# A change to a kernel

A Trainium2 kernel in raw Bass. Each change is traced through the code before it is run; then its result is given, and at the end why.

## The inputs

From the reference program:

~~~python
D_MODEL = 1024
BATCH = 1
SEQ = 512
DEPTH = 1
D_MIX = D_MODEL
ATTN_WIDTH = D_MIX // 2
HEAD_DIM = 64
N_HEADS = ATTN_WIDTH // HEAD_DIM
CONV_WIDTH = D_MIX - ATTN_WIDTH
CONV_GROUPS = CONV_WIDTH // HEAD_DIM
CONV_K = 31
D_IN = 3 * ATTN_WIDTH + N_HEADS + 2 * CONV_WIDTH
D_FF = int(math.ceil((8 * D_MODEL / 3) / 256) * 256)
Q_BLOCK = 128
N_MOD = 6
EPS = 1e-6
DEPTH_2 = 2
N_A_LAYERS = DEPTH_2 // 2
N_B_LAYERS = DEPTH_2 - N_A_LAYERS
M_EXPAND = 2
M_D_INNER = M_EXPAND * D_MODEL
M_HEADDIM = 64
M_HEADS = M_D_INNER // M_HEADDIM
M_GROUPS = 4
M_D_STATE = 128
M_D_CONV = 4
M_CHUNK = 128
M_CONV_DIM = M_D_INNER + 2 * M_GROUPS * M_D_STATE
M_IN_DIM = 2 * M_D_INNER + 2 * M_GROUPS * M_D_STATE + M_HEADS
SB_HEAD_DIM = 64
SB_HEADS = D_MODEL // SB_HEAD_DIM
SB_WIDTH = SB_HEADS * SB_HEAD_DIM
SB_BLOCK = 128
_drawn_inputs = setup_inputs
def setup_inputs(seed=0):
    out = dict(first_inputs(seed))
    for name, value in second_inputs(seed + 1).items():
        if name != "x":
            out[name + "_2"] = value
    return out
def setup_inputs(seed=0):
    import zlib
    import numpy as np
    out = dict(_drawn_inputs(seed))
    spreads = {}
    factors = {'conv_b': 8.0,
     'conv_ln_g': 3.706,
     'conv_ln_b': 8.0,
     'mix_pre_g': 2.847,
     'mix_post_g': 3.576,
     'ffn_pre_g': 2.721,
     'ffn_post_g': 4.053,
     'ada_b': 3.491,
     'ada_b_2': 4.789,
     'norm_g_2': 2.669,
     'm_conv_b_2': 8.0,
     'm_d_2': 11.914,
     'm_norm_g_2': 4.145,
     'kv_ada_b_2': 8.0,
     'kv_norm_g_2': 8.0}
    for name, (base, spread) in spreads.items():
        noise = np.random.default_rng([zlib.crc32(name.encode()), seed]).standard_normal(out[name].shape)
        drawn = base * np.exp(spread * noise) if base else spread * noise
        out[name] = __import__('jax').numpy.asarray(drawn.astype(out[name].dtype))
    for name, factor in factors.items():
        out[name] = (out[name] * factor).astype(out[name].dtype)
    return out
~~~

## The kernel

This version passes the check below. Parts that the changes do not touch are left out, as marked.

~~~python
from contextlib import ExitStack
import numpy as np
import concourse.bass as bass
from concourse import mybir
F32 = mybir.dt.float32
F32R = mybir.dt.float32r
ALU = mybir.AluOpType
ACT = mybir.ActivationFunctionType
AX = mybir.AxisListType
P = 128
S = 512
TB = S // P
D = 1024
KT = D // P
# ... lines 15 to 34 left out
FIRST = {}
# ... lines 36 to 39 left out
COUNT = dict(SEGS)
# ... lines 41 to 45 left out
ADA_FIRST = 10
# ... lines 47 to 56 left out
CST = dict(ident=0, upper=1, neg_after=2, neg_from=3, ones=4)
# ... lines 58 to 70 left out
def build(nc, x_in, panels, ada, vecs, cst, w_f, w_dt, x_kept, ac_rows, out):
    ctx = ExitStack()
    with ctx:
        def sem(name):
            return ctx.enter_context(nc.semaphore(name))
        def sbuf(scope, name, shape, dt=F32):
            return scope.enter_context(nc.sbuf_tensor(name, shape, dt))
# ... lines 78 to 94 left out
        eps = sbuf(ctx, "eps", [P, 1])
        exact = sbuf(ctx, "exact", [P, 4, P], F32R)
        ps = ctx.enter_context(nc.psum_tensor("ps", [P, 8, S], F32))
        MODB = 4
        ident = consts[:, CST["ident"], :]
        ones = consts[:, CST["ones"], :]
# ... lines 101 to 117 left out
        acc_ready = sem("acc_ready")
        mod_done = sem("mod_done")
# ... lines 120 to 125 left out
        mod_read = sem("mod_read")
# ... lines 127 to 131 left out
        def load_ada(e, c, i):
            if c >= ADA_OWN + 2:
                e.wait_ge(acc_ready, at(c - 1, i))
# ... lines 135 to 141 left out
        def split_lo(e, c, i):
            e.wait_ge(hi_split, at(c + 1, i))
            e.tensor_tensor(wlo[:, c % 2, :, :], raw[:, c % 2, :, :], whi[:, c % 2, :, :].bitcast(F32),
                            ALU.subtract).then_inc(lo_split, 1)
        def ada_reduce(e, c, i, sums=None):
# ... lines 147 to 151 left out
            for width, before, done in ((4, ada_mul, ada_add), (2, ada_add, ada_add2), (1, ada_add2, acc_ready)):
                e.wait_ge(before, at(c + 1 - ADA_POOL, i))
                if width == 1 and sums is None:
                    e.wait_ge(mod_done, at(c - 1, i))
# ... lines 156 to 158 left out
        def ada_columns(e, c, i):
            e.wait_ge(acc_ready, at(c + 1, i))
# ... lines 161 to 164 left out
            mm.then_inc(mod_done, 1)
        def ada_direct(e, c):
# ... lines 167 to 172 left out
            mm.then_inc(mod_done, 1)
            e.sem_inc(acc_ready, 1)
        def read_mod(e, a0, a1, bank=MODB):
            e.wait_ge(mod_done, a1)
            lo, hi = 2 * a0, 2 * a1
            e.tensor_tensor(mod[:, lo:hi], ps[:, bank, lo:hi], v("ada_b")[:, lo:hi], ALU.add).then_inc(mod_read, 1)
        PASSES = ((whi, 0), (whi, 1), (wlo, 0))
        def in_panel(e, c, qc, i, src, by_token):
            e.wait_ge(lo_split, at(c + 1, i))
            e.wait_ge(pair_free[qc % 2], qc // 2 + 1 + i)
            for b in range(TB if by_token else 2):
                for k in range(KT):
                    for n, (w, part) in enumerate(PASSES):
                        flags = dict(start=(k == 0 and n == 0), stop=(k == KT - 1 and n == 2))
# ... lines 187 to 194 left out
        def stream(e, name, *, load=False, hi=False, lo=False, keep_last=0):
            c0, n = FIRST[name], COUNT[name]
            def step(i, u):
                if load:
                    load_panel(e, c0 + u + 4, i)
                if hi:
                    split_hi(e, c0 + u + 2, i)
                if lo:
                    split_lo(e, c0 + u + 2, i)
            ahead = 4 if load else 2
            whole = min(n, NPAN - ahead - c0)
            if whole == n:
                pairs(e, n - keep_last, step)
            else:
                for k in range(whole):
                    step(k // 2, k % 2)
        nsem = {k: sem(k) for k in ("bank_done", "kept", "sq_ready", "ss_used", "std_ready", "rs_ready", "spread", "scaled",
                                    "x_new0", "x_new1", "h0_ready", "hi_ready", "lo_ready", "coef_ready", "out_ready",
# ... lines 213 to 219 stand in the diff
            for name, n in used.items():
                done[name] += n
            return lambda name, count: (nsem[name], base[name] + count)
# ... lines 223 to 245 stand in the diff
            def bank_written(e, j):
                if j < KT - 1:
                    e.wait_ge(*no("bank_done", j + 1))
                else:
                    e.wait_ge(panels_used, last + 1)
            def on_pe(pe, part):
                for j, b in enumerate(ORDER):
# ... lines 253 to 275 stand in the diff
                    if j >= 3:
                        act.wait_ge(*no("ss_used", j - 2))
                    act.activation(sq[:, j % 3, :], ps[:, k, :], ACT.Square).then_inc(N["sq_ready"], 1)
                token_std(act, no, 0, ORDER[0])
                split_hi(act, last + 2, 0)
                for j, k in enumerate(ORDER):
                    act.wait_ge(*no(f"x_new{j % 2}", j // 2 + 1))
                    if j >= 1:
# ... lines 284 to 293 stand in the diff
                dve.wait_ge(*no("kept", KT))
                dve.wait_ge(*no("spread", 1))
                for j, k in enumerate(ORDER):
                    dve.tensor_tensor(y[:, k, :], y[:, k, :], ps[:, ORDER[0], :], ALU.mult).then_inc(N["scaled"], 1)
# ... lines 298 to 307 stand in the diff
            def on_pool(pool):
                for j in range(0, KT, 2):
# ... lines 310 to 316 stand in the diff
            def coefs(dve):
                dve.scalar_tensor_tensor(out=coef[:, slot, :], in0=m(sc), scalar=1.0, in1=gain, op0=ALU.add,
                                         op1=ALU.mult).then_inc(N["coef_ready"], 1)
            def on_dve(dve, k0=0, k1=KT):
                if k0 == 0:
                    dve.wait_ge(*no("coef_ready", 1))
                def lo(k):
                    dve.wait_ge(*no("hi_ready", k + 1))
                    dve.scalar_tensor_tensor(out=tlo[:, k, :], in0=h0[:, k % 2, :], scalar=m(sh)[:, k:k + 1],
                                             in1=thi[:, k, :].bitcast(F32), op0=ALU.add,
                                             op1=ALU.subtract).then_inc(N["lo_ready"], 1)
                for k in range(k0, k1):
                    if k >= 2:
                        dve.wait_ge(*no("lo_ready", k - 1))
                    dve.scalar_tensor_tensor(out=h0[:, k % 2, :], in0=x[:, k, :], scalar=coef[:, slot, k:k + 1], in1=rs,
                                             op0=ALU.mult, op1=ALU.mult).then_inc(N["h0_ready"], 1)
                    if k > k0:
                        lo(k - 1)
                lo(k1 - 1)
            def on_act(act, k0=0, k1=KT):
                for k in range(k0, k1):
                    act.wait_ge(*no("h0_ready", k + 1))
                    act.activation(thi[:, k, :], h0[:, k % 2, :], ACT.Identity,
                                   bias=m(sh)[:, k:k + 1]).then_inc(N["hi_ready"], 1)
            def on_pe(pe, c, qc):
                pe.wait_ge(pair_free[qc % 2], qc // 2 + 1)
                pe.wait_ge(lo_split, c + 1)
                for k in range(KT):
                    pe.wait_ge(*no("lo_ready", k + 1))
                    for b in range(2):
                        for n, (w, part) in enumerate(PASSES):
                            mm = pe.matmul(ps[:, 2 * (qc % 2) + b, :], w[:, c % 2, 2 * k + b, :],
                                           (thi, tlo)[part][:, k, :], start=(k == 0 and n == 0),
                                           stop=(k == KT - 1 and n == 2), skip_group_check=True)
                mm.then_inc(panels_used, 1)
            def all_low(e):
                e.wait_ge(*no("lo_ready", KT))
            return dict(coefs=coefs, dve=on_dve, act=on_act, pe=on_pe, all_low=all_low)
        read_counts = {(0, ADA_FIRST): 1, (10, 12): 2, (12, 20): 3, (20, 41): 4, (41, 54): 5, (54, 56): 6}
# ... lines 356 to 402 left out
        with ExitStack() as seg:
            first = sbuf(seg, "first", [P, ADA_OWN, KT, 256])
            xsq = sbuf(seg, "xsq", [P, 3, S])
# ... lines 406 to 419 left out
            with nc.Block() as block:
# ... lines 421 to 438 left out
                def _(act):
# ... lines 440 to 444 left out
                    for k in range(KT):
                        if k >= 3:
                            act.wait_ge(xss, k - 2)
                        act.activation(xsq[:, k % 3, :], x[:, k, :], ACT.Square).then_inc(xsq_ready, 1)
                    act.wait_ge(xss, KT)
                    act.wait_ge(pair_free[0], 1)
                    act.activation(rs0[:], ps[:, 0, :], ACT.Sqrt, bias=eps[:, 0:1], scale=1.0 / D).then_inc(x_std, 1)
# ... lines 452 to 463 left out
                def _(dve):
                    dve.memset(eps[:], EPS).then_inc(pair_free[0], 1)
                    dve.memset(coef[:], 0.0).then_inc(pair_free[1], 1)
                    dve.sem_inc(acc_ready, ADA_OWN)
# ... lines 468 to 470 left out
                    for c in range(ADA_FIRST):
                        if c == 3:
                            dve.wait_ge(x_std, 1)
                            dve.reciprocal(rs0[:], rs0[:]).then_inc(x_rs, 1)
                        src = landing(c)
                        counted = first_acc if c < ADA_OWN else acc_ready
                        if c % 2 in slot_user:
                            dve.wait_ge(mod_done, slot_user[c % 2] + 1)
# ... lines 479 to 502 left out
                def _(pe):
                    pe.wait_ge(ada_chain, 1)
                    pe.wait_ge(setup, 32)
                    for c in range(ADA_OWN):
# ... lines 507 to 515 left out
                        mm.then_inc(mod_done, 1)
# ... lines 517 to 519 left out
            with nc.Block() as block:
# ... lines 521 to 527 left out
                def _(dve):
                    read_mod(dve, 0, ADA_FIRST)
                    dve.wait_ge(mod_read, read_counts[(0, ADA_FIRST)])
                    head["coefs"](dve)
                    head["dve"](dve)
        with ExitStack() as kept:
            macc = sbuf(kept, "macc", [P, 8, 256])
            with ExitStack() as seg:
# ... lines 536 to 564 left out
                a0, w0 = ADA_FIRST, FIRST["wo"]
# ... lines 566 to 594 left out
                post1 = post_norm("mix_post", "g1", y1, room[:, 0:3, :], w0 + 3, late=(12, 20, lambda a: macc[:, a - 12, :]))
                pre1 = pre_norm(v("ffn_pre"), "sc2", "sh2", hhi, hlo, room[:, 3:5, :], ps[:, ORDER[1], :])
                with nc.Block() as block:
                    @block.sync
                    def _(sp):
# ... lines 600 to 602 left out
                        for kind, j in ((one[0], int(one[1:])) for one in order):
                            if kind == "a":
                                if j < 14:
                                    sp.wait_ge(mod_done, j - 1)
# ... lines 607 to 612 left out
                    def _(pool):
                        pool.tensor_tensor(sel[:], ident[:, 0:H1], ident[:, 32:32 + H1], ALU.add).then_inc(A["sel"], 1)
# ... lines 615 to 623 left out
                    def _(pe):
# ... lines 625 to 714 left out
                        def mean():
                            pe.wait_ge(A["tap"], len(TAPS))
                            pe.wait_ge(mod_read, read_counts[(10, 12)])
# ... lines 718 to 720 left out
                        def variance():
                            pe.wait_ge(A["centred"], CT)
                            for j in range(CT):
                                pe.wait_ge(A["sq"], j + 1)
# ... lines 725 to 727 left out
                        for n in range(NU + 3):
# ... lines 729 to 736 left out
                            if n in (13, 14):
                                if n == 13:
                                    pe.wait_ge(lo_split, w0 + 1)
# ... lines 740 to 769 left out
                        for r in range(1, 3):
                            pe.wait_ge(lo_split, w0 + r + 1)
# ... lines 772 to 777 left out
                        pe.wait_ge(lo_split, w0 + 4)
# ... lines 779 to 782 left out
                    def _(act):
                        for s in range(DENSE):
                            pair = s % 2
                            bank = ps[:, 2 * pair:2 * pair + 2, :]
# ... lines 787 to 789 left out
                            elif s == 4:
                                act.activation(qhi[:, 0:2, :], bank, ACT.Copy, scale=scale).then_inc(A["qkhi"], 1)
                            elif s == 5:
                                act.activation(khi[:, 0:2, :], bank, ACT.Copy).then_inc(A["qkhi"], 1)
# ... lines 794 to 832 left out
                        for n in range(NU + 4):
                            if n >= 7 and n % 4 == 3:
                                out_hi((n - 7) // 4)
                            if n < NU:
# ... lines 837 to 840 left out
                                for e in range(2):
                                    ins = act.activation(pm[:, n % 3, e, 0:nk], ps[:, 2 + e, 0:nk], ACT.Exp,
                                                         bias=nmx[:, 2 * n + e:2 * n + e + 1],
# ... lines 844 to 847 left out
                            if n in (16, 17):
                                for j in (2 * n - 32, 2 * n - 31):
                                    act.wait_ge(A["centred"], j + 1)
                                    act.activation(lsq[:, j, :], cv[:, j, :], ACT.Square).then_inc(A["sq"], 1)
# ... lines 852 to 856 left out
                        act.activation(lrs[:], ps[:, 4, :], ACT.Sqrt, bias=eps[:, 0:1], scale=1.0 / AW).then_inc(A["std"], 1)
                        split_hi(act, w0 + 2, 0)
                        act.wait_ge(panels_used, 10)
                        for j in range(CT):
                            act.wait_ge(A["scaled"], j + 1)
                            act.activation(lsq[:, j, :], cv[:, j, :], ACT.Silu, bias=v("ln_b", j)).then_inc(A["silu"], 1)
# ... lines 863 to 870 left out
                    def _(dve):
# ... lines 872 to 876 left out
                        for s in range(DENSE):
                            pair = s % 2
                            bank = ps[:, 2 * pair:2 * pair + 2, :]
# ... lines 880 to 898 left out
                            if s == 4:
# ... lines 900 to 909 left out
                                dve.tensor_tensor_scan(ncum, ones[0:H1, 0:1].to_broadcast([H1, S]), nlf, 0.0,
# ... lines 911 to 918 left out
                        def take_half(H):
# ... lines 920 to 929 left out
                            if b == 1:
                                split_lo(dve, c + 2, 0)
# ... lines 932 to 935 left out
                        for n in range(NU + 4):
# ... lines 937 to 942 left out
                            if 1 <= n <= NU:
                                dve.wait_ge(A["exp"], n)
                                dve.reciprocal(rinv[:, 2 * n - 2:2 * n], rsum[:, 2 * n - 2:2 * n]).then_inc(A["rinv"], 1)
                            if n in HALF_AT:
# ... lines 947 to 952 stand in the diff
                            if n == NU:
                                dve.wait_ge(A["mean"], 1)
                                for j in range(CT):
# ... lines 956 to 960 left out
                        dve.reciprocal(lrs[:], lrs[:]).then_inc(A["rstd"], 1)
# ... lines 962 to 964 left out
                                                     op0=ALU.mult, op1=ALU.mult).then_inc(A["scaled"], 1)
                        split_lo(dve, w0 + 2, 0)
                        for j in range(CT):
# ... lines 968 to 975 stand in the diff
                        dve.wait_ge(mod_read, read_counts[(12, 20)])
                        pre1["coefs"](dve)
                        pre1["dve"](dve)
        with ExitStack() as kept:
            macc2 = sbuf(kept, "macc2", [P, 9, 256])
            fg = sbuf(kept, "fg", [P, 2, S])
            def sums(a):
                if a < 50:
                    return macc2[:, a - 41, :]
                return fg[:, (a - 50) // 2, (a % 2) * 256:(a % 2) * 256 + 256]
            with ExitStack() as seg:
# ... lines 987 to 992 left out
                c0, q0, a0 = FIRST["ffn_in"], 10, 20
                parts = [(0, ADA_C2 - a0), (ADA_C2 - a0, FT - 1)]
                with nc.Block() as block:
                    @block.sync
                    def _(sp):
                        pairs(sp, FT - 1, lambda i, r: (load_panel(sp, c0 + r + 4, i), load_ada(sp, a0 + r + 2, i)))
                        load_panel(sp, c0 + 5, (FT - 2) // 2)
                    @block.gpsimd
                    def _(pool):
                        for lo, hi in parts:
                            pairs(pool, hi - lo, lambda i, r, lo=lo: ada_reduce(pool, a0 + lo + r, i))
# ... lines 1004 to 1012 left out
                    def _(dve):
                        def step(i, r):
# ... lines 1015 to 1025 left out
                            split_lo(dve, c0 + r + 2, i)
                        pairs(dve, FT, step)
                        read_mod(dve, 20, 41)
                    @block.tensor
                    def _(pe):
                        pairs(pe, FT - 1, lambda i, r: (in_panel(pe, c0 + 1 + r, q0 + 1 + r, i, (hhi, hlo), False),
                                                        ada_columns(pe, a0 + r, i)))
                c0 = FIRST["ffn_out"]
                last = c0 + COUNT["ffn_out"] - 1
                post2 = post_norm("ffn_post", "g2", y_place[:, 0:KT, :], y_place[:, 8:11, :], last, late=(41, 54, sums))
                pre2 = pre_norm(v("norm2", 0, KT), "msc", "msh", hhi, hlo, y_place[:, 11:13, :],
                                ps[:, ORDER[1], :])
                with nc.Block() as block:
# ... lines 1039 to 1049 left out
                    def _(pool):
                        for a in range(41, 54):
                            ada_reduce(pool, a, 0, sums(a))
                        post2["pool"](pool)
                    @block.scalar
                    def _(act):
                        act.activation(warm[:], ones[:, 0:1], ACT.Sqrt)
                        stream(act, "ffn_out", hi=True, keep_last=1)
                        post2["act"](act)
# ... lines 1059 to 1065 stand in the diff
                    @block.tensor
                    def _(pe):
                        def panel(c, i, k):
                            pe.wait_ge(lo_split, at(c + 1, i))
# ... lines 1070 to 1073 left out
                        def product(c, i, kt, b, k2):
                            for j, (w, part) in enumerate(PASSES):
                                src = (fhi, flo)[part]
                                mm = pe.matmul(ps[:, b, :], w[:, c % 2, k2 * 8 + b, :],
                                               src[:, kt, :] if isinstance(i, int) else src[:, bass.ds(kt + i * 4, 1), :],
                                               start=kt == 0 and j == 0, stop=kt == FT - 1 and j == 2,
                                               skip_group_check=True)
# ... lines 1081 to 1085 left out
                        panel(last - 1, 0, FT - 4)
                        pe.wait_ge(lo_split, last + 1)
                        post2["pe"](pe, lambda b: [product(last, 0, FT - 2 + k2, b, k2) for k2 in range(2)][1])
                        pre2["pe"](pe, FIRST["xbc"], 32)
        with ExitStack() as seg:
# ... lines 1091 to 1100 left out
            G = {k: sem("g_" + k) for k in ("z", "gated", "sq", "ss", "std", "rs", "scaled", "hi", "lo")}
            c0, q0 = FIRST["xbc"], 32
            with ExitStack() as tmp:
# ... lines 1104 to 1112 left out
                with nc.Block() as block:
# ... lines 1114 to 1123 left out
                    def _(act):
                        act.activation(aneg[:, 0:1], v("a_log"), ACT.Exp).then_inc(dt_seq, 1)
                        def step(i, r):
                            pair = (q0 + r) % 2
                            act.wait_ge(panels_used, at(c0 + r + 1, i))
                            for b in range(2):
# ... lines 1130 to 1132 left out
                                act.activation(xbc[:, bass.ds(t, 1), :], ps[:, 2 * pair + b, :], ACT.Identity,
                                               bias=vec[:, bass.ds(bc, 1)],
# ... lines 1135 to 1212 left out
            def norm_part(dve, g):
                dve.wait_ge(G["std"], g + 1)
                dve.reciprocal(state[:, g, :], state[:, g, :]).then_inc(G["rs"], 1)
# ... lines 1216 to 1220 left out
            def lo_part(dve, g):
                for t in range(4 * g, 4 * g + 4):
                    hi, lo = hi_lo(t)
                    dve.wait_ge(G["hi"], t + 1)
                    dve.tensor_tensor(lo, xbc[:, t, :], hi.bitcast(F32), ALU.subtract).then_inc(G["lo"], 1)
# ... lines 1226 to 1229 left out
            with ExitStack() as tmp:
# ... lines 1231 to 1248 left out
                xsq = seg_t[:].rearrange("p a h t -> p a (h t)")
# ... lines 1250 to 1253 left out
                with nc.Block() as block:
                    @block.sync
                    def _(sp):
                        sp.wait_ge(rows_stored, 16 * TB)
                        sp.wait_ge(x_stored, 16)
                        for n in range(NN):
# ... lines 1260 to 1264 left out
                            sp.dma_start(bc[:, n % 2, :, :],
                                         ac_rows[b * HB:(b + 1) * HB, c * P:(c + 1) * P].unsqueeze(0)
                                         .to_broadcast([P, HB, P])).then_inc(M[f"bc{n % 2}"], 16)
# ... lines 1268 to 1273 left out
                    def _(pe):
# ... lines 1275 to 1291 left out
                        def squares(g):
                            if g >= 2:
                                pe.wait_ge(G["std"], g - 1)
                            for t in range(4 * g, 4 * g + 4):
                                pe.wait_ge(G["sq"], t + 1)
# ... lines 1297 to 1363 left out
                        def m_panel(k):
# ... lines 1365 to 1370 left out
                            for j in range(4):
                                parts = hi_lo(4 * g + j)
                                if half == 0:
                                    pe.wait_ge(G["lo"], 4 * g + j + 1)
# ... lines 1375 to 1377 left out
                        def m_part(k, j, f):
                            half, g = divmod(k, MG)
                            for n, (wt, part) in enumerate(PASSES):
                                mm = pe.matmul(ps[:, 4 * half + f, :], wt[:, (cm + k) % 2, 4 * j + f, :],
                                               hi_lo(4 * g + j)[part], start=(g == 0 and j == 0 and n == 0),
                                               stop=(g == MG - 1 and j == 3 and n == 2), skip_group_check=True)
# ... lines 1384 to 1386 left out
                        for k in range(2 * MG - 1):
                            m_panel(k)
                            for t in {4: (0, 1), 5: (2, 3)}.get(k, ()):
                                token_sums(pe, no, 0, t, xsq, 0)
                        k = 2 * MG - 1
                        pe.wait_ge(lo_split, cm + k + 1)
                        for f in range(4):
# ... lines 1394 to 1403 stand in the diff
                        act.wait_ge(M["cols_c"], 3)
                        act.wait_ge(M["wend0"], 1)
                        act.activation(dend[:], dend[:], ACT.Exp).then_inc(M["ends"], 1)
# ... lines 1407 to 1420 left out
                        def group_squares(g):
                            for t in range(4 * g, 4 * g + 4):
# ... lines 1423 to 1425 left out
                                act.activation(gsq[:, t % 4, :], xbc[:, t, :], ACT.Square).then_inc(G["sq"], 1)
                        def x_square(act, t):
# ... lines 1428 to 1430 left out
                            act.activation(xsq[:, t % 2, :], x[:, t, :], ACT.Square).then_inc(nsem["sq_ready"], 1)
                        def group_std(g):
                            act.wait_ge(G["ss"], 4 * g + 4)
                            act.activation(state[:, g, :], ps[:, 4 + g % 2, :], ACT.Sqrt, bias=eps[:, 0:1],
# ... lines 1435 to 1497 left out
                    def _(dve):
# ... lines 1499 to 1504 left out
                        def difference(n):
# ... lines 1506 to 1515 left out
                            if c:
                                dve.wait_ge(M["grow"], n + 1 - NB)
                                dve.tensor_tensor(ce[:, n % 2, :, :], ce[:, n % 2, :, :],
                                                  xbc[:, MT + MG + b // 2, c * P:(c + 1) * P].unsqueeze(1)
                                                  .to_broadcast([P, HB, P]), ALU.mult).then_inc(M["ce"], 1)
# ... lines 1521 to 1585 left out
                        def x_step(t):
# ... lines 1587 to 1592 left out
                            dve.scalar_tensor_tensor(out=x[:, t, :], in0=ps[:, t, :], scalar=m("mg")[:, t:t + 1],
                                                     in1=x[:, t, :], op0=ALU.mult,
                                                     op1=ALU.add).then_inc(nsem["x_new1"], 1)
# ... lines 1596 to 1603 left out
        with ExitStack() as seg:
# ... lines 1605 to 1624 left out
            pre4 = pre_norm(v("norm2", KT, KT), "ssc", "ssh", h2hi, h2lo, h0, ps[:, 7, :], slot=2)
            fin = counting(bank_done=KT - 1, x_new1=KT, sq_ready=KT, ss_used=KT, std_ready=1, rs_ready=1, spread=1,
                           out_ready=KT, out_stored=16 * KT)
            fsq = v2[:].rearrange("p a (b s) -> p (a b) s", b=2)
# ... lines 1629 to 1640 left out
            with nc.Block() as block:
                @block.sync
                def _(sp):
# ... lines 1644 to 1657 left out
                    sp.dma_start(x[:], x_kept).then_inc(x_back, 16)
                    for k in range(KT):
                        sp.wait_ge(*fin("out_ready", k + 1))
                        sp.dma_start(out[ORDER[k]], y[:, ORDER[k], :]).then_inc(nsem["out_stored"], 16)
# ... lines 1662 to 1667 stand in the diff
                        nk = (n % TB + 1) * P
                        pool.wait_ge(B["rest"], n + 1)
                        pool.tensor_tensor(sig[:, n % 3, :, 0:nk], sig[:, n % 3, :, 0:nk],
                                           rest[:, n % 2, :, S - nk + 1:S + 1], ALU.mult).then_inc(B["am"], 1)
                @block.tensor
                def _(pe):
                    pre3["pe"](pe, c0, q0)
                    for j in range(1, 9):
# ... lines 1676 to 1682 stand in the diff
                        t, qb = divmod(n, TB)
                        nk = (qb + 1) * P
                        nw = max(nk, 2 * P)
# ... lines 1686 to 1692 left out
                        for u, (q, k) in enumerate(((qhi, khi), (qhi, klo), (qlo, khi))):
                            for e in range(2):
                                r0 = HD * e
                                pe.matmul(ps[:, 2 + e, 0:nw], q[r0:r0 + HD, t % QS, qb * P:nk],
                                          k[r0:r0 + HD, t, 0:nw], start=u == 0, stop=False, skip_group_check=True)
                        for e in range(2):
                            mm = pe.matmul(ps[:, 2 + e, qb * P:nk], ident_r, exact[:, CST["neg_from"], :],
                                           start=False, stop=True, skip_group_check=True)
                        mm.then_inc(B["z_done"], 1)
                    def turn(n):
# ... lines 1703 to 1705 left out
                        for e in range(2):
                            for kb in range(n % TB + 1):
                                mm = pe.transpose(ps[:, 5 + e, kb * P:(kb + 1) * P],
                                                  sig[:, n % 3, e, kb * P:(kb + 1) * P], ident)
                        mm.then_inc(B["t_done"], 1)
                    def values(n):
                        t, qb = divmod(n, TB)
                        pe.wait_ge(B["amt"], n + 1)
                        if n == TB:
                            pe.wait_ge(mod_read, read_counts[(54, 56)])
# ... lines 1716 to 1745 left out
                    def out_part(r, b, k2i):
                        for u, (w, part) in enumerate(PASSES):
                            mm = pe.matmul(ps[:, b, :], w[:, (sb0 + r) % 2, k2i * 8 + b, :],
# ... lines 1749 to 1751 left out
                                           skip_group_check=True)
# ... lines 1753 to 1805 left out
                    pe.wait_ge(lo_split, sb0 + 4)
                    pe.wait_ge(B["olo"], 8)
                    for j, b in enumerate(ORDER):
# ... lines 1809 to 1817 stand in the diff
                def _(act):
                    pre3["act"](act)
                    for j in range(9):
                        pair = (q0 + j) % 2
                        act.wait_ge(panels_used, c0 + j + 1)
                        bank = ps[:, 2 * pair:2 * pair + 2, :]
                        if 4 <= j < 8:
                            r = j - 4
                            act.activation(v2[:, :, r * 256:(r + 1) * 256],
                                           bank.rearrange("p a (b c) -> p (a b) c", b=2),
                                           ACT.Copy).then_inc(pair_free[pair], 1)
                        elif j < 4:
                            act.activation(khi[:, 2 * j:2 * j + 2, :], bank, ACT.Copy).then_inc(B["khi"], 1)
                        else:
                            act.activation(qhi[:, 0:2, :], bank, ACT.Copy, scale=scale).then_inc(B["qhi"], 1)
                        split_hi(act, c0 + j + 2, 0)
                        if j < 2:
                            pre4["act"](act, 4 * j, 4 * j + 4)
                    act.wait_ge(acc_ready, NADA)
# ... lines 1837 to 1876 left out
                    act.activation(warm[:], ones[:, 0:1], ACT.Sqrt)
# ... lines 1878 to 1880 left out
                    for j, k in enumerate(ORDER):
                        act.wait_ge(*fin("x_new1", j + 1))
                        act.activation(fsq[:, j, :], x[:, k, :], ACT.Square).then_inc(nsem["sq_ready"], 1)
                    token_std(act, fin, 0, ORDER[0])
                @block.vector
                def _(dve):
                    pre3["coefs"](dve)
                    pre4["coefs"](dve)
                    pre3["dve"](dve)
                    split_lo(dve, c0 + 1, 0)
                    dve.memset(zero[:], 0.0).then_inc(B["zero"], 1)
                    dve.memset(rest[:, :, :, S:S + 1], 1.0).then_inc(B["zero"], 1)
                    for j in range(9):
                        pair = (q0 + j) % 2
                        bank = ps[:, 2 * pair:2 * pair + 2, :]
                        if j < 4:
                            dve.wait_ge(B["khi"], j + 1)
                            dve.tensor_tensor(klo[:, 2 * j:2 * j + 2, :], bank,
                                              khi[:, 2 * j:2 * j + 2, :].bitcast(F32),
                                              ALU.subtract).then_inc(pair_free[pair], 1)
                        elif j == 8:
                            dve.wait_ge(B["qhi"], 1)
                            dve.scalar_tensor_tensor(out=qlo[:, 0:2, :], in0=bank, scalar=scale,
                                                     in1=qhi[:, 0:2, :].bitcast(F32), op0=ALU.mult,
                                                     op1=ALU.subtract).then_inc(pair_free[pair], 1)
# ... lines 1906 to 1912 stand in the diff
                        name, i, b, c = half_of(mh)
                        if name == "z":
                            slot = (2 * i + b) % 4
# ... lines 1916 to 1924 left out
                        if b == 1:
                            split_lo(dve, c + 2, 0)
                    def gate(t):
# ... lines 1928 to 1937 left out
                    for n in range(NU + 6):
                        if n < NU:
                            nk = (n % TB + 1) * P
                            dve.wait_ge(B["keep"], n + 1)
                            for e in range(2):
                                turned = rest[:, n % 2, e, S - nk:S][:, ::-1]
                                scan = dve.tensor_tensor_scan(turned, turned, zero[:, 0:1].to_broadcast([P, nk]),
# ... lines 1945 to 1948 left out
                        if n >= 7 and (n - 3) % 4 == 0:
                            gate((n - 3) // 4 - 1)
# ... lines 1951 to 1955 left out
                    for j, k in enumerate(ORDER):
                        if j < KT - 1:
                            dve.wait_ge(*fin("bank_done", j + 1))
                        else:
                            dve.wait_ge(panels_used, sb0 + 4)
                        dve.scalar_tensor_tensor(out=x[:, k, :], in0=ps[:, k, :], scalar=m("sg")[:, k:k + 1],
                                                 in1=x[:, k, :], op0=ALU.mult,
                                                 op1=ALU.add).then_inc(nsem["x_new1"], 1)
                    token_rs(dve, fin, 0)
                    dve.wait_ge(*fin("x_new1", KT))
                    dve.wait_ge(*fin("spread", 1))
                    for k in ORDER:
                        dve.scalar_tensor_tensor(out=y[:, k, :], in0=x[:, k, :], scalar=v("final", k),
                                                 in1=ps[:, ORDER[0], :], op0=ALU.mult,
                                                 op1=ALU.mult).then_inc(nsem["out_ready"], 1)
# ... lines 1971 to 2045 left out
~~~

## The check

Each version is built for the chip and then run in the instruction-level simulator with its race detector on. The run must end, and the outputs must be finite and agree with the reference within bounds. A version can fail by a data race, a semaphore race, a deadlock, NaN or inf, wrong values, a read of memory that it has not written, or a refusal by the build. The simulator fills memory that was never written with NaN and refuses most reads of bytes that still belong to an earlier tile.

## Change 1, to the kernel above

~~~diff
--- before.py
+++ after.py
@@ -213,7 +213,7 @@
                                     "out_stored")}
         done = {k: 0 for k in nsem}
         warm = sbuf(ctx, "warm", [P, 1])
-        rsq = sbuf(ctx, "rsq", [P, 2, TB])
+        rsq = sbuf(ctx, "rsq", [P, P])
         ORDER = [7, 6, 0, 1, 2, 3, 4, 5]
         def counting(**used):
             base = dict(done)
@@ -223,23 +223,24 @@
         def token_sums(pe, no, s, j, sq, bank):
             pe.wait_ge(*no("sq_ready", s * KT + j + 1))
             for b in range(TB):
-                mm = pe.matmul(ps[:, bank, b:b + 1], sq[:, (s * KT + j) % sq.shape[1], b * P:(b + 1) * P], ones[:, 0:1], start=j == b == 0,
-                               stop=j == KT - 1, skip_group_check=True)
+                mm = pe.matmul(ps[32 * b:32 * b + 32, bank, 0:P], ones[:, 0:32],
+                               sq[:, (s * KT + j) % sq.shape[1], b * P:(b + 1) * P], start=j == 0, stop=j == KT - 1,
+                               skip_group_check=True)
             mm.then_inc(nsem["ss_used"], 1)
         def token_std(act, no, s, bank):
             act.wait_ge(*no("ss_used", (s + 1) * KT))
-            act.activation(rsq[:, s, :], ps[:, bank, 0:TB], ACT.Sqrt, bias=eps[:, 0:1],
+            act.activation(rsq[:], ps[:, bank, 0:P], ACT.Sqrt, bias=eps[:, 0:1],
                            scale=1.0 / D).then_inc(nsem["std_ready"], 1)
         def token_rs(dve, no, s):
             dve.wait_ge(*no("std_ready", s + 1))
-            dve.reciprocal(rsq[:, s, :], rsq[:, s, :]).then_inc(nsem["rs_ready"], 1)
+            dve.reciprocal(rsq[:], rsq[:]).then_inc(nsem["rs_ready"], 1)
         def spread(pe, no, s, bank):
             pe.wait_ge(*no("rs_ready", s + 1))
             for b in range(TB):
-                mm = pe.matmul(ps[:, bank, b * P:(b + 1) * P], rsq[:, s, b:b + 1].to_broadcast([P, P]), ident, start=True,
-                               stop=True)
+                mm = pe.matmul(ps[:, bank, b * P:(b + 1) * P], ident[:, 32 * b:32 * b + 1].to_broadcast([P, P]), rsq[:],
+                               start=True, stop=True)
             mm.then_inc(nsem["spread"], 1)
-        def post_norm(post, gate, y, sq, last, late=None):
+        def post_norm(post, gate, y, sq, last, late):
             N = nsem
             no = counting(bank_done=KT - 1, kept=KT, sq_ready=2 * KT, ss_used=2 * KT, std_ready=2, rs_ready=2, spread=2,
                           scaled=KT, x_new0=KT // 2, x_new1=KT // 2, coef_ready=1)
@@ -253,23 +254,28 @@
                     part(b).then_inc(N["bank_done"] if j < KT - 1 else panels_used, 1)
                     if j == 2:
                         pe.wait_ge(*no("kept", 1))
+                        token_sums(pe, no, 0, 0, sq, ORDER[0])
                     if j >= 2:
-                        token_sums(pe, no, 0, j - 2, sq, ORDER[0])
-                for j in (KT - 2, KT - 1):
-                    token_sums(pe, no, 0, j, sq, ORDER[0])
+                        token_sums(pe, no, 0, j - 1, sq, ORDER[0])
+                token_sums(pe, no, 0, KT - 1, sq, ORDER[0])
                 spread(pe, no, 0, ORDER[0])
                 pe.wait_ge(*no("kept", KT))
-                if late:
-                    a0, a1, sums = late
-                    pe.wait_ge(acc_ready, a1)
-                    for a in range(a0, a1):
-                        for b in range(2):
-                            mm = pe.matmul(ps[:, MODB, 2 * a + b:2 * a + b + 1], sums(a)[:, b * P:(b + 1) * P],
-                                           ones[:, 0:1], start=True, stop=True)
-                        mm.then_inc(mod_done, 1)
+                a0, a1, sums = late
+                more = a1 - a0 - KT
+                def columns(a):
+                    pe.wait_ge(acc_ready, a + 1)
+                    for b in range(2):
+                        mm = pe.matmul(ps[:, MODB, 2 * a + b:2 * a + b + 1], sums(a)[:, b * P:(b + 1) * P],
+                                       ones[:, 0:1], start=True, stop=True)
+                    mm.then_inc(mod_done, 1)
+                for a in range(a0, a0 + more):
+                    columns(a)
                 for j in range(KT):
                     token_sums(pe, no, 1, j, sq, ORDER[1])
+                    if a0 + more + j < a1 - 1:
+                        columns(a0 + more + j)
                 spread(pe, no, 1, ORDER[1])
+                columns(a1 - 1)
             def on_act(act):
                 for j, k in enumerate(ORDER):
                     bank_written(act, j)
@@ -284,10 +290,13 @@
                         act.wait_ge(*no("ss_used", KT + j - 2))
                     act.activation(sq[:, (KT + j) % 3, :], x[:, k, :], ACT.Square).then_inc(N["sq_ready"], 1)
                 token_std(act, no, 1, ORDER[1])
-            def on_dve(dve):
+            def coefs(dve):
                 dve.tensor_tensor(coef[:, 0, :], v(post), m(gate), ALU.mult).then_inc(N["coef_ready"], 1)
                 dve.wait_ge(*no("coef_ready", 1))
+            def on_dve(dve):
                 for j, k in enumerate(ORDER):
+                    if j == 2:
+                        split_lo(dve, last + 1, 0)
                     dve.wait_ge(*no("sq_ready", j + 1))
                     dve.tensor_scalar(y[:, k, :], ps[:, k, :], coef[:, 0, k:k + 1], None, ALU.mult).then_inc(N["kept"], 1)
                 token_rs(dve, no, 0)
@@ -298,10 +307,9 @@
                     if j % 2:
                         dve.wait_ge(*no("scaled", j + 1))
                         dve.tensor_tensor(x[:, k, :], x[:, k, :], y[:, k, :], ALU.add).then_inc(N["x_new1"], 1)
-                if late:
-                    read_mod(dve, late[0], late[1])
                 split_lo(dve, last + 2, 0)
                 token_rs(dve, no, 1)
+                read_mod(dve, late[0], late[1])
                 dve.wait_ge(*no("spread", 2))
                 for r in range(2):
                     dve.wait_ge(*no(f"x_new{r}", KT // 2))
@@ -310,7 +318,7 @@
                     k = ORDER[j]
                     pool.wait_ge(*no("scaled", j + 1))
                     pool.tensor_tensor(x[:, k, :], x[:, k, :], y[:, k, :], ALU.add).then_inc(N["x_new0"], 1)
-            return dict(pe=on_pe, act=on_act, dve=on_dve, pool=on_pool)
+            return dict(pe=on_pe, act=on_act, coefs=coefs, dve=on_dve, pool=on_pool)
         def pre_norm(gain, sc, sh, thi, tlo, h0, rs, slot=1):
             N = nsem
             no = counting(coef_ready=1, h0_ready=KT, hi_ready=KT, lo_ready=KT)
@@ -947,6 +955,9 @@
                                 take_half(HALF_AT[n])
                             if n == 11:
                                 read_mod(dve, 10, 12)
+                            if n == 12:
+                                dve.wait_ge(mod_read, read_counts[(10, 12)])
+                                post1["coefs"](dve)
                             if n < NU:
                                 conv_taps(dve, done_taps, done_taps + UNIT_TAPS[n])
                                 done_taps += UNIT_TAPS[n]
@@ -968,8 +979,7 @@
                             dve.wait_ge(A["chi"], j + 1)
                             dve.tensor_tensor(hlo[:, CT + j, :], lsq[:, j, :], hhi[:, CT + j, :].bitcast(F32),
                                               ALU.subtract).then_inc(A["clo"], 1)
-                        for r in range(3, 5):
-                            split_lo(dve, w0 + r, 0)
+                        split_lo(dve, w0 + 3, 0)
                         dve.sem_inc(pair_free[0], 1)
                         dve.sem_inc(pair_free[1], 2)
                         post1["dve"](dve)
@@ -1059,7 +1069,9 @@
                         pre2["act"](act)
                     @block.vector
                     def _(dve):
-                        stream(dve, "ffn_out", lo=True, keep_last=1)
+                        dve.wait_ge(mod_read, read_counts[(20, 41)])
+                        post2["coefs"](dve)
+                        stream(dve, "ffn_out", lo=True, keep_last=2)
                         post2["dve"](dve)
                         pre2["coefs"](dve)
                         pre2["dve"](dve)
@@ -1394,10 +1406,9 @@
                             for j in range(4):
                                 mm = m_part(k, j, f)
                             mm.then_inc(nsem["bank_done"] if f < 3 else panels_used, 1)
-                            if f >= 2:
-                                token_sums(pe, no, 0, f + 2, xsq, 0)
-                        for t in (6, 7):
-                            token_sums(pe, no, 0, t, xsq, 0)
+                            if f >= 1:
+                                token_sums(pe, no, 0, f + 3, xsq, 0)
+                        token_sums(pe, no, 0, 7, xsq, 0)
                         spread(pe, no, 0, 7)
                     @block.scalar
                     def _(act):
@@ -1662,6 +1673,7 @@
                     sp.wait_ge(*fin("out_stored", 16 * KT))
                 @block.gpsimd
                 def _(pool):
+                    pre4["all_low"](pool)
                     for r in range(2):
                         ada_reduce(pool, NADA - 2 + r, 0)
                     for n in range(NU):
@@ -1676,7 +1688,7 @@
                         if j == 8:
                             pre4["all_low"](pe)
                         in_panel(pe, c0 + j, q0 + j, 0, (h2hi, h2lo) if j == 8 else (hhi, hlo), 4 <= j < 8)
-                        if j == 3:
+                        if j == 6:
                             for r in range(2):
                                 ada_columns(pe, NADA - 2 + r, 0)
                     def logits(n):
@@ -1809,9 +1821,11 @@
                         for k2i in range(2):
                             mm = out_part(3, b, k2i)
                         mm.then_inc(nsem["bank_done"] if j < KT - 1 else panels_used, 1)
+                        if j == 2:
+                            token_sums(pe, fin, 0, 0, fsq, ORDER[0])
                         if j >= 3:
-                            token_sums(pe, fin, 0, j - 3, fsq, ORDER[0])
-                    for j in range(KT - 3, KT):
+                            token_sums(pe, fin, 0, j - 2, fsq, ORDER[0])
+                    for j in range(KT - 2, KT):
                         token_sums(pe, fin, 0, j, fsq, ORDER[0])
                     spread(pe, fin, 0, ORDER[0])
                 @block.scalar
@@ -1906,7 +1920,7 @@
                         split_lo(dve, c0 + j + 2, 0)
                         if j < 2:
                             pre4["dve"](dve, 4 * j, 4 * j + 4)
-                        if j == 4:
+                        if j == 7:
                             read_mod(dve, NADA - 2, NADA)
                     dve.wait_ge(B["zero"], 2)
                     def turn_half(mh):
~~~

### Trace

1. Hunks in order.
- `rsq` goes from `[P, 2, TB]` to `[P, P]`.
- `token_sums` writes `ps[32b:32b+32, bank, 0:P]` with 32 stationary columns; `token_std`, `token_rs` and `spread` follow that layout.
- `post_norm` PE: sums move one bank earlier, and late columns interleave with the second sums.
- `post_norm` DVE: `coefs` split out, `split_lo(last + 1)` at j == 2, `read_mod` after `token_rs(1)`.
- Attention block: post1 coefs at n == 12; only `w0 + 3` split outside.
- `ffn_out` DVE: a `mod_read` wait, coefs, `keep_last=2`.
- Mixer tail and final norm: sums one bank earlier.
- Last segment: pool waits `all_low`; the ada columns move from j 3 to 6, the read from j 4 to 7.

2. Layout arithmetic. `ones[:, 0:32]` as stationary and a `[128, 128]` slice of sq as moving give, on partitions 32b..32b+31, the column sums of token block b. Sqrt and reciprocal act on all 128 rows, each of them written. `spread` uses `ident[:, 32*b:32*b+1]` broadcast, so its stationary matrix has ones in row 32b only; the output is `rsq[32b, n]` on every partition at columns b*128..b*128+127. This is the required broadcast.

3. Does `start=j == 0` for every b erase another block's sum? The Trainium skill's PSUM page states that on trn2 a first matmul clears the bank only for the 32-partition quadrants written. Block b owns quadrant b, so the starts at j = 0 do not meet. Output starts 0, 32, 64, 96 are legal column-tile starts on the TensorE page, and different column tiles may share a bank. Operands are F32, N = 128. Closed.

4. `rsq` had two slots and now has one. Second write: `token_std(1)` waits `ss_used` 2*KT. PE issues `spread(0)` before `token_sums(1, ...)`, and the TensorE page states that matmuls complete in program order, so the reads of spread 0 precede that count. Spread 0 itself waited for the DVE reciprocal through `rs_ready`. The next norm's first std likewise waits on sums that PE issues after the earlier spread. Closed. The growth is 480 bytes per partition; the total cannot be formed.

5. Earlier sums in `post_norm`. At j == 2 PE has done `bank_done` 3. `kept` 1 covers the DVE read of bank 7, and `sq_ready` 1 the Activation read, so overwriting bank 7 is safe. Sum 1 needs `sq_ready` 2, hence bank 6, finished at j = 1. Middle trip j = 5: sum 4 needs the square of trip 4, finished on PE. Last j = 7: sum 6, with bank 3's successor bank 4 at `bank_done` 7. Then sum 7 waits on `panels_used`. The square of trip 7 waits `ss_used` 5, given earlier. No cycle.

6. Late columns. For (12, 20) `more` = 0: j = 0..6 gives 12..18, then 19 after spread 1. For (41, 54) `more` = 5: 41..45, then 46..52, then 53. Every column is produced once. They write bank 4 only after `kept` KT, and the sums run in bank 6. `read_mod` waits `mod_done` 20 or 54, reached after all bank-4 writes.
Is there a cycle around the last column? Spread 1 needs `rs_ready` 2, and `token_rs(1)` now stands before `read_mod`. So DVE gives it first, PE runs spread and column 19, and `read_mod` proceeds. The move is what makes this order work.

7. `acc_ready` is now awaited at a + 1, not only at a1. Could 13 be met by the wrong increment? `ada_direct` also increments it, with `e.sem_inc(acc_ready, 1)`, but on PE, the waiting engine, earlier in its program. With those counted, each further value comes from the reductions in a's order. Post2 has `for a in range(41, 54)` on one pool queue. Which engine makes post1's reductions is left out; nothing printed shows another order.

8. Does the later `read_mod` expose a reader? pre1 is preceded by a wait on `read_counts[(12, 20)]`. pre2 has no such wait: `post2["dve"]`, then `pre2["coefs"]` reads `m("msc")`. Formerly `read_mod` preceded `token_rs(1)`, so the `spread` 2 wait covered it; now it does not, and the VectorE page says a same-engine read after write is not safe by itself. So the question is whether msc lies in 41..53. Four columns of 256 make one vector of 1024: the first six take 0..23, and the sizes leave three mixer vectors and five others for 24..55. In the inputs' order the mixer's shift, scale and gate take 24..35, so msc and msh come from `read_mod(dve, 20, 41)`, in an earlier block. sg must be last, since only 54..55 are read late. The map itself is left out, so this closes by the layout, with some doubt.

9. Coefs. g1 is vector 2, columns 8..11, read by (0, 10) and (10, 12). At n == 12 the new wait for `read_counts[(10, 12)]` = 2 follows the read issued at n == 11. g2 is 20..23, covered by count 4, which the new wait names. `coef[:, 0, :]` belongs to post norms; pre norms use slots 1 and 2. The `coef_ready` order post1, pre1, post2, pre2 matches the order of `counting` calls.

10. Splits. In post1 last + 1 = w0 + 4: w0 + 3 outside, w0 + 4 inside, so the sequence is unchanged. FT = 22, so `ffn_out` has 11 panels if two row tiles make one panel; `keep_last=2` gives u = 0..8, ending at c0 + 10 = last, and the inner split does last + 1. PE's wait for `lo_split` last + 1 is met before the post norm starts, and `split_hi` for last + 1 is in Activation's stream with `keep_last=1`. An odd count of steps is already used with `FT - 1`. For post1 Activation's line for w0 + 4 is left out; DVE formerly awaited it before the norm, so it stands ahead of any square. No cycle.

11. Mixer tail: f = 1 issues sum 4, whose bank 4 finished at f = 0; f = 2 and 3 give 5 and 6; then 7. With (0, 1) and (2, 3) earlier, all eight appear once and in order. Final norm: j = 2 sum 0, j = 3..7 sums 1..5, then 6 and 7. Each trails its bank, and `sq_ready` orders the reuse of bank 7.

12. Last segment. Pool waits `lo_ready` KT, which DVE completes at j = 1 with Activation's help, neither waiting on pool before then. PE after j = 6 waits for the two reductions. Panel 8's low half is split by DVE at j = 6, before its j = 7 wait for `mod_done`. At j = 7 DVE's `split_lo` needs Activation after panel 7, which PE reaches. `values` waits for `read_counts[(54, 56)]` at n == TB, after this read. In-panel banks are 0..3, so bank 4 is not overwritten between write and read.

13. Weighing. No certain fault appears. The riskiest new access is pre2's read of mod after the moved `read_mod`, closed by `read_mod(dve, 20, 41)` if msc lies where the order of inputs puts it. The single `rsq` is closed by the `ss_used` wait in `token_std`. The remaining doubt is the left-out ada map and space. The forecast is a pass.

Verdict before the run: it passes the check (chance of passing: 82 in 100).

### Result

The version passed the check. It also gave the right result on a Trainium2 chip.

## Why change 1 passed

A near version failed with a data race:

~~~text
PsumBankConflict: PSUM bank conflict (core 0): PE WRITE(ps) and the earlier PE WRITE(ps) both use PSUM bank 7, partitions 0-31, and nothing orders them: the earlier instruction is PE instruction #1213 and engine PE is only synchronized with PE instructions through #1212. PSUM collision: two Tensor Engine matmuls from different row tiles (stationary operands at SBUF partitions 0 and 32, tiling mode 32x128) write the same PSUM bank quadrant (partitions 0-127 and 0-127) without ordering. The PE array runs different row tiles of one tiling mode concurrently; on trn2 this is NRT error 1004 (PSUM_COLLISION) at 4 or more fp32 columns per matmul and silently wrong sums at 1-2 columns.
[cut]
~~~

From that version to this one:

~~~diff
--- before.py
+++ after.py
@@ -238,5 +238,5 @@
             pe.wait_ge(*no("rs_ready", s + 1))
             for b in range(TB):
-                mm = pe.matmul(ps[:, bank, b * P:(b + 1) * P], ones[32 * b:32 * b + 1, :], rsq[32 * b:32 * b + 1, :],
+                mm = pe.matmul(ps[:, bank, b * P:(b + 1) * P], ident[:, 32 * b:32 * b + 1].to_broadcast([P, P]), rsq[:],
                                start=True, stop=True)
             mm.then_inc(nsem["spread"], 1)
~~~

The place most easily broken is `spread`. Each 32-row band of `rsq` now holds a different token block, so block b must be picked from its own band (here from row 32b) and copied to every partition, with all four matmuls of a call writing one PSUM bank (bank 7, which is `ORDER[0]`, or bank 6, `ORDER[1]`, in the second spread of `post_norm`).

The passing line uses `ident[:, 32 * b:32 * b + 1].to_broadcast([P, P])` as stationary operand and the whole `rsq[:]` as moving operand. Both span 128 partitions from partition 0, so every matmul uses the full height of the array, which is one row tile. The zeros of the identity column discard the other rows, and the PE finishes the matmuls in program order.

The near version used `ones[32 * b:32 * b + 1, :]` with `rsq[32 * b:32 * b + 1, :]`. Its operands start at partitions 0, 32, 64 and 96, hence different row tiles. The message names "stationary operands at SBUF partitions 0 and 32, tiling mode 32x128" writing bank 7, which fits b = 0 and b = 1 of that loop. The deciding rule is in the message and on the PSUM and TensorE pages: row tiles of one tiling mode run concurrently and may not write one bank quadrant unordered.

`token_sums` does split its output by quadrant, but those are column tiles with a full 128-row contraction, which the PSUM page allows in one bank, and each `start` clears only its own quadrant.

The trace in hindsight. The forecast was right. No printed line contradicts any step. Step 2 derived that the stationary matrix "has ones in row 32b only", which is the reason the result is correct, and step 3 cleared the quadrant writes of `token_sums`. The trace did not ask whether `spread`'s operands share one row tile, the exact risk the near version shows; its riskiest access was pre2's read of `mod` instead. Step 8 rested on a guessed order of the ada vectors, and steps 7 and 10 on left-out lines. The pass settles those doubts for this build, and the space doubt.

To carry over. When a matmul is changed to read a slice of partitions, check the start partition of its operands: matmuls from different row tiles of one tiling mode must not write the same PSUM bank quadrant unordered, while a full-height operand with a selector column stays in one row tile.
